# A change to a kernel

A Trainium2 kernel in Tile. Each change is traced through the code before it is run; then its result is given, and at the end why.

## The inputs

From the reference program:

~~~python
D_MODEL = 1024
BATCH = 1
SEQ = 256
DEPTH = 2
N_MIXERS = 3
D_PLE = 256
NORM_EPS = 1e-6
Q_BLOCK = 128
NEG_INF = -1e30
MLA_HEADS = 16
MLA_Q_RANK = 384
MLA_KV_RANK = 256
MLA_NOPE = 64
MLA_ROPE = 32
MLA_V = 64
ROPE_THETA = 10000.0
DIL_PATTERNS = ((128, 1), (512, 4), (2048, 16))
DIL_GROUPS = len(DIL_PATTERNS)
DIL_HEADS = 16
DIL_HEAD_DIM = 64
REL_BUCKETS = 32
REL_MAX_DIST = 2048
FOX_HEADS = 16
FOX_HEAD_DIM = 64
D_FF = -(-8 * D_MODEL // (3 * 256)) * 256
GRID_W = 64
CTX_LEN = 256
EPS = 1e-6
NEG_INF_2 = -1e30
DA_HEADS = 4
DA_HEAD_DIM = 64
DA_QK_WIDTH = DA_HEADS * 2 * DA_HEAD_DIM
DA_V_WIDTH = DA_HEADS * 2 * DA_HEAD_DIM
ROPE_AXIS = DA_HEAD_DIM // 2
ROPE_HALF = ROPE_AXIS // 2
SG_CHUNK = 128
SG_GROUPS = 4
SG_WIDTH = 512
SG_GROUP_DIM = SG_WIDTH // SG_GROUPS
NA_HEADS = 8
NA_HEAD_DIM = 64
NA_WIDTH = NA_HEADS * NA_HEAD_DIM
NA_ROWS_MAX = 8
NA_COLS = 16
N_BRANCH = 3
BRANCH_WIDTH = 512
OFF_KA = 0
OFF_VA = OFF_KA + DA_QK_WIDTH
OFF_KC = OFF_VA + DA_V_WIDTH
def setup_inputs(seed=0):
    out = dict(first_inputs(seed))
    for name, value in second_inputs(seed + 1).items():
        if name != "x":
            out[name + "_2"] = value
    return out
def setup_inputs(seed=0):
    import zlib
    import numpy as np
    out = dict(_drawn_inputs(seed))
    spreads = {}
    factors = {'b_ada_2': 4.078,
     'g_norm_mix_2': 8.0,
     'g_norm_ffn_2': 8.0,
     'da_lambda_2': 8.0,
     'da_subln_g_2': 8.0,
     'sg_ln_g_2': 8.0,
     'sg_ln_b_2': 8.0,
     'sg_b_2': 8.0,
     'na_rpb_2': 8.0,
     'moe_b_group_2': 8.0,
     'moe_b_router_2': 8.0,
     'g_final_2': 2.823}
    for name, (base, spread) in spreads.items():
        noise = np.random.default_rng([zlib.crc32(name.encode()), seed]).standard_normal(out[name].shape)
        drawn = base * np.exp(spread * noise) if base else spread * noise
        out[name] = jnp.asarray(drawn.astype(out[name].dtype))
    for name, factor in factors.items():
        out[name] = (out[name] * factor).astype(out[name].dtype)
    return out
~~~

## The kernel

This version passes the check below. Parts that the changes do not touch are left out, as marked.

~~~python
import math
import numpy as np
import concourse.bass as bass
import concourse.tile as tile
from concourse import mybir
F32 = mybir.dt.float32
F32R = mybir.dt.float32r
BF16 = mybir.dt.bfloat16
I32 = mybir.dt.int32
U32 = mybir.dt.uint32
AF = mybir.ActivationFunctionType
ALU = mybir.AluOpType
PSUM = bass.MemoryType.PSUM
D = 1024
S = 256
DFF = 2816
NEG = -1e30
NRAW = 4
NSPLIT = 3
NGB = 5
NEARLY = ((1, 3), (3, 2))
def t5_buckets():
    n = np.arange(256)
    nf = np.maximum(n.astype(np.float32), np.float32(1.0))
    large = 16 + (np.log(nf / np.float32(16)) / np.float32(math.log(2048 / 16)) * np.float32(16)).astype(np.int32)
    large = np.minimum(large, 31)
    return np.where(n < 16, n, large)
def build_consts():
    parts, off = [], {}
    def add(name, a):
        a = np.asarray(a, np.float32)
        full = np.zeros((128, a.shape[1]), np.float32)
        full[:a.shape[0]] = a
        off[name] = (sum(p.shape[1] for p in parts), a.shape[0], a.shape[1])
        parts.append(full)
# ... lines 36 to 47 left out
    add("acos", np.tile(np.cos(angs), (2, 1)))
    add("asin", np.tile(np.sin(angs), (2, 1)))
# ... lines 50 to 77 left out
FILL = dict(mla_end=5, ffn=([0] * 11, [0] * 11), ffn_end=(3, 3), ple_end=(3, 5), dil_end=8,
            dil=([0] * 9, [0] * 9, [1] * 5 + [0] * 4, [1] * 5 + [0] * 4))
CONSTS, COFF, CSPLIT = build_consts()
def build(nc, tc, I, O, stop=""):
    from contextlib import ExitStack, contextmanager
    ctx = ExitStack()
    V, A, T, G, SP = nc.vector, nc.scalar, nc.tensor, nc.gpsimd, nc.sync
    cpool = ctx.enter_context(tc.tile_pool(name="const", bufs=1))
    rpool = ctx.enter_context(tc.tile_pool(name="raw", bufs=NRAW))
    gpool = ctx.enter_context(tc.tile_pool(name="glob", bufs=1))
    tiny = ctx.enter_context(tc.tile_pool(name="tiny", bufs=4))
    cur = {}
    @contextmanager
    def phase(name, nblk, nsm, nrow=1, nraw=0, ring=0):
        with tc.tile_pool(name=name, bufs=1, reuse_waits="tile") as p:
            cur.update(pool=p, nblk=nblk, nsm=nsm, nrow=nrow, nraw=nraw, ring=ring, i=0)
            yield p
    bg = []
    def fill(n=1):
        while n and bg:
            if next(bg[0], bg) is bg:
                bg.pop(0)
            else:
                n -= 1
    class Weave:
        def __init__(self, gens, units, slots):
            self.g, self.r, self.a = list(gens), units / slots, 0.0
        def step(self):
            self.a += self.r
            while self.a >= 1 and self.g:
                self.a -= 1
                if next(self.g[0], self) is self:
                    self.g.pop(0)
        def finish(self):
            for g in self.g:
                for _ in g:
                    pass
            self.g = []
    def pipelined(n, stages, between=None):
        for s in range(n + len(stages) - 1):
            for j in reversed(range(len(stages))):
                if 0 <= s - j < n:
                    stages[j](s - j)
            if between:
                between()
    def run(gen):
        for _ in gen:
            pass
    def blk(shape, dt=F32, name="blk", glob=False):
        n = 1
        for d in shape[1:]:
            n *= d
        assert n <= 2048
        if glob:
            t = gpool.tile([128, 2048], dt, tag="g8", name=name, bufs=NGB)
        else:
            t = cur["pool"].tile([128, 2048], dt, tag="b8", name=name, bufs=cur["nblk"])
        v = t[:shape[0], :n]
        if len(shape) == 3:
            v = v.rearrange("p (a b) -> p a b", b=shape[2])
        elif len(shape) == 4:
            v = v.rearrange("p (a b c) -> p a b c", b=shape[2], c=shape[3])
        return v
    def small(n=512, dt=F32, name="small"):
        assert n <= 512
        t = cur["pool"].tile([128, 512], dt, tag="s2", name=name, bufs=cur["nsm"])
        return t[:, :n]
    mpool = ctx.enter_context(tc.tile_pool(name="mod", bufs=2))
    dpool = ctx.enter_context(tc.tile_pool(name="dram", bufs=1, space=bass.MemoryType.DRAM))
    pp = ctx.enter_context(tc.tile_pool(name="ps", bufs=1, space=PSUM))
    def ps_mm():
        return pp.tile([128, 512], F32, tag="mm", name="mm", bufs=4)
    def ps_tp():
        return pp.tile([128, 512], F32, tag="tp", name="tp", bufs=3)
    def ps_po():
        return pp.tile([128, 512], F32, tag="po", name="po", bufs=1)
    h = cpool.tile([128, 2, D], F32, name="h")
    for t in range(2):
        SP.dma_start(h[:, t], I["x"][0, t * 128:(t + 1) * 128, :])
    consts = cpool.tile([128, CSPLIT], F32, name="consts")
    SP.dma_start(consts[:, :128], I["consts"][:, :128])
    def const(name):
        o, r, w = COFF[name]
        return consts[:r, o:o + w]
    ident = const("ident")
    def dram(ap, offset, pattern):
        return bass.AP(tensor=ap.tensor, offset=ap.offset + offset, ap=pattern)
    NR = 101
    with tc.tile_pool(name="gin", bufs=1, reuse_waits="tile") as gp:
        grow = gp.tile([128, 128], F32, name="grow")
# ... lines 168 to 175 left out
        gcol = cpool.tile([128, 128], F32, name="gcol")
# ... lines 177 to 179 left out
    def load_raw(ap):
# ... lines 181 to 185 left out
        if i < NRAW:
            raw = rpool.tile([128, 2048], F32, tag="raw", name="raw")
        else:
            raw = cur["pool"].tile([128, 2048], F32, tag="raw2", name="raw2", bufs=cur["nraw"])
# ... lines 190 to 196 left out
    def load_exp(ap):
# ... lines 198 to 204 left out
        for a, tag in enumerate(("hi", "lo")):
            raw = gpool.tile([128, 1024], F32R, tag=tag, name=tag, bufs=NSPLIT)
# ... lines 207 to 210 left out
    class W:
        def __init__(self, ap, eng=None):
# ... lines 213 to 216 left out
            for k0 in range(0, kn, per):
                n = min(per, kn - k0)
                hi = gpool.tile([128, 1024], F32R, tag="hi", name="hi", bufs=NSPLIT)
                lo = gpool.tile([128, 1024], F32R, tag="lo", name="lo", bufs=NSPLIT)
# ... lines 221 to 225 left out
        def __call__(self, k, c0, c1):
            p = self.parts[k // self.per]
            return p[0][:, k % self.per, c0:c1], p[1][:, k % self.per, c0:c1]
    load_w = W
    def mm3(ps, l, r, first, last):
        (lh, ll), (rh, rl) = l, r
        T.matmul(ps, lhsT=lh, rhs=rh, start=first, stop=False)
        T.matmul(ps, lhsT=lh, rhs=rl, start=False, stop=False)
        T.matmul(ps, lhsT=ll, rhs=rh, start=False, stop=last)
    def rsqrt(ssq, n, inv_d):
        x = tiny.tile([128, n], F32, tag=f"rx{n}", name="rx")
        y = tiny.tile([128, n], F32, tag=f"ry{n}", name="ry")
        t = tiny.tile([128, n], F32, tag=f"rt{n}", name="rt")
        V.tensor_scalar(x, ssq, inv_d, 1e-6, op0=ALU.mult, op1=ALU.add)
        V.tensor_scalar(y.bitcast(I32), x.bitcast(I32), -0.5, 1597463007.0, op0=ALU.mult, op1=ALU.add)
        V.tensor_scalar(x, x, -0.5, None, op0=ALU.mult)
        for _ in range(3):
            V.tensor_tensor(t, y, y, op=ALU.mult)
            V.tensor_tensor(t, t, x, op=ALU.mult)
            V.scalar_tensor_tensor(y, t, 1.5, y, op0=ALU.add, op1=ALU.mult)
        return y
    def rsqrt2(s0, s1, inv_d):
        x, xm, y, t, b = (tiny.tile([128, 1], F32, tag=n, name=n, bufs=6) for n in ("qx", "qm", "qy", "qt", "qb"))
# ... lines 249 to 259 left out
    def sumsq_v(scr, src, acc):
        V.tensor_tensor_reduce(out=scr, in0=src, in1=src, scale=1.0, scalar=0.0, op0=ALU.mult, op1=ALU.add,
                               accum_out=acc)
    def sumsq_a(scr, src, acc):
        A.activation(scr, src, AF.Square, accum_out=acc)
# ... lines 265 to 286 left out
    def row_rstd(hv, scr):
        ss = tiny.tile([128, 2], F32, tag="ssr", name="ssr")
        for n in range(2):
            sumsq_a(scr[:, n * 512:(n + 1) * 512], hv[:, n * 512:(n + 1) * 512], ss[:, n:n + 1])
        return rsqrt2(ss[:, 0:1], ss[:, 1:2], 1.0 / D)
    def norm_tm(h, nt, rowv=None, glob=True):
        xn = blk([128, nt, D], name="xn", glob=glob)
        for t in range(nt):
            r = row_rstd(h[:, t], xn[:, t])
            for n in range(2):
                ns = slice(n * 512, n * 512 + 512)
                if rowv is None:
                    V.tensor_scalar(xn[:, t, ns], h[:, t, ns], r, None, op0=ALU.mult)
                else:
                    V.scalar_tensor_tensor(xn[:, t, ns], h[:, t, ns], r, rowv[:, ns], op0=ALU.mult, op1=ALU.mult)
        return xn
    def norm_to_fm(h, nt, gidx):
        xn = norm_tm(h, nt)
        xh = blk([128, 8, nt * 128], F32R, name="xh", glob=True)
        xl = blk([128, 8, nt * 128], F32R, name="xl", glob=True)
        to_fm(xn, 8, nt, xh, xl, lambda k: gcol[:, gidx * 8 + k:gidx * 8 + k + 1])
        return xh, xl
    def brow(ap, n):
        t = small(n, name="brow")
        tc.keep_in_program_order(SP.dma_start(t, dram(ap, 0, [[0, 128], [1, n]])))
        return t
    def bcast_row(ap, n):
        t = cur["pool"].tile([128, 1024], F32, tag="row", name="row", bufs=cur["nrow"])[:, :n]
        SP.dma_start(t, dram(ap, 0, [[0, 128], [1, n]]))
        return t
    def token_order(kq, nt):
        if kq:
            return [(kk, t) for t in range(nt) for kk in range(4)]
        return [(kk, t) for kk in range(4) for t in range(nt)]
    class OutProj:
        def __init__(self, kc, wtile, banks):
            self.kc, self.wtile, self.j = kc, wtile, 0
            self.ys = [[banks[0](), banks[1]()], [banks[2](), banks[3]()]]
        def mms(self, xs, w, k, t):
            l = tuple(x[:, k % 8, t * 128:(t + 1) * 128] for x in xs[k // 8])
            for n in range(2):
                mm3(self.ys[t][n], l, w(k % 2, n * 512, (n + 1) * 512), k == 0, k == self.kc - 1)
        def upto(self, xs, j1):
            for j in range(self.j, j1):
                w = self.wtile(j)
                order = [(kk, t) for t in range(2) for kk in range(2)] if 2 * j + 2 == self.kc else \
                    [(kk, t) for kk in range(2) for t in range(2)]
                for kk, t in order:
                    self.mms(xs, w, 2 * j + kk, t)
            self.j = j1
        def finish(self, grow_t, h):
            for t in range(2):
                ss = tiny.tile([128, 2], F32, tag="ssr", name="ssr")
# ... lines 340 to 350 left out
    def out_norm_residual(xs, kc, wtile, grow_t, h, then=None):
        o = OutProj(kc, wtile, (ps_mm, ps_mm, ps_mm, ps_po))
        o.upto(xs, kc // 2)
        more = then() if then else None
        o.finish(grow_t, h)
        return more
    late = {}
    def rope_tables():
        SP.dma_start(consts[:, 128:], I["consts"][:, 128:CSPLIT])
        posi = cpool.tile([128, 2], I32, name="posi")
        SP.dma_start(posi, I["positions"][0].rearrange("(t p) -> p t", p=128))
        posf = cpool.tile([128, 2], F32, name="posf")
        V.tensor_copy(posf, posi)
        ang = cpool.tile([128, 2, 16], F32, name="ang")
        for t in range(2):
            V.tensor_scalar(ang[:, t, :], const("inv"), posf[:, t:t + 1], None, op0=ALU.mult)
        red = cpool.tile([128, 2, 16], F32, name="red")
        nn = cpool.tile([128, 2, 16], F32, name="nn")
# ... lines 369 to 376 left out
        PI_ = 3.1415925
        sin = cpool.tile([128, 2, 16], F32, name="sin")
        cos = cpool.tile([128, 2, 16], F32, name="cos")
        V.tensor_scalar(cos, red, math.pi / 2, None, op0=ALU.add)
        V.tensor_scalar(nn, cos, math.pi, -2 * math.pi, op0=ALU.is_gt, op1=ALU.mult)
        V.tensor_tensor(cos, cos, nn, op=ALU.add)
# ... lines 383 to 387 left out
    def setup():
        condT = cpool.tile([128, 8, 36], F32, name="condT")
# ... lines 390 to 401 left out
        lsum = tiny.tile([128, 2, 2], F32, tag="lsum", name="lsum", bufs=1)
# ... lines 403 to 409 left out
        neglam = cpool.tile([128, 2], F32, name="neglam")
# ... lines 411 to 413 left out
        sublng = cpool.tile([128, 2], F32, name="sublng")
# ... lines 415 to 417 left out
        for l in range(2):
            nb = dpool.tile([128, 128], F32, name=f"nb{l}")
# ... lines 420 to 429 left out
    def mla_layer():
        j = 0
        with phase("mla", 7, 7) as mp:
# ... lines 433 to 445 left out
            kr0 = mp.tile([128, 2, 32], F32, name="kr0")
            for t in range(2):
                p0, p1 = pa[t]
                ss = tiny.tile([128, 3], F32, tag="ss3", name="ss3")
# ... lines 450 to 458 left out
            kr = mp.tile([128, 2, 32], F32, name="kr")
            t1 = mp.tile([128, 2, 16], F32, name="t1")
            t2 = mp.tile([128, 2, 16], F32, name="t2")
# ... lines 462 to 515 left out
            sums = mp.tile([128, 2, 16], F32, name="sums")
            cm = mp.tile([128, 384], F32, name="cm")
# ... lines 518 to 521 left out
            for hg in range(2):
# ... lines 523 to 532 left out
                def scores(h8):
# ... lines 534 to 537 left out
                    mx = tiny.tile([128, 2], F32, tag="mx", name="mx")
# ... lines 539 to 542 left out
                    nm = tiny.tile([128, 2], F32, tag="nm", name="nm")
                    V.tensor_scalar(nm, mx, -scale, None, op0=ALU.mult)
                    st[h8] = sm, nm
                def probs(h8):
                    hd = hg * 8 + h8
                    sm, nm = st[h8]
                    A.activation(sm[:, 0:128], sm[:, 0:128], AF.Exp, bias=nm[:, 0:1], scale=scale,
                                 accum_out=sums[:, 0, hd:hd + 1])
                    A.activation(sm[:, 128:384], sm[:, 128:384], AF.Exp, bias=nm[:, 1:2], scale=scale,
                                 accum_out=sums[:, 1, hd:hd + 1])
                    st[h8] = sm
                def turn(h8):
                    p = ps_tp()
                    for b in range(3):
                        T.transpose(p[:, b * 128:(b + 1) * 128], st[h8][:, b * 128:(b + 1) * 128], ident)
                    pT = small(384, name="pT")
                    (A.copy if h8 % 2 else V.tensor_copy)(pT, p[:, :384])
                    st[h8] = pT
                def values(h8):
# ... lines 562 to 569 left out
                    if oc == 3:
                        rs = tiny.tile([128, 2, 4], F32, tag="rs4", name="rs")
# ... lines 572 to 585 left out
    def dil_bias():
        gb = dpool.tile([48, 512], F32, name="gb")
# ... lines 588 to 599 left out
    def dil_layer():
        with phase("dil", 5, 5) as mp:
# ... lines 602 to 604 left out
            sums = mp.tile([128, 2, 16], F32, name="sums")
# ... lines 606 to 609 left out
            for qd in range(4):
                q, k_, v = (blk([128, 3, 2, 256], name=n) for n in ("q", "k", "v"))
                for g in range(3):
                    for c, dst in enumerate((q, k_, v)):
# ... lines 614 to 617 left out
                        for k0 in (0, 4):
                            for i in range(2):
                                for k in range(k0, k0 + 4):
# ... lines 621 to 625 left out
                                    mm3(ps[i][:, :256], l, r, k == 0, k == 7)
                        for i, p in enumerate(ps):
                            if c == 0:
                                A.activation(dst[:, g, i], p[:, :256], AF.Copy, scale=0.125)
# ... lines 630 to 634 left out
                for hh in range(4):
                    hd = qd * 4 + hh
                    r0, cc = (hh % 2) * 64, hh // 2
                    bias = mp.tile([128, 3, 256], F32, tag="bias", name="bias", bufs=2)
                    SP.dma_start(bias, dram(late["gbias"], hd * 512, [[1, 128], [16 * 512, 3], [1, 256]]))
                    s1 = mp.tile([128, 3, 256], F32, tag="s1", name="s1", bufs=2)
                    s0 = mp.tile([128, 3, 128], F32, tag="s0", name="s0", bufs=2)
                    mx = tiny.tile([128, 2, 3], F32, tag="mx6", name="mx6")
                    for g in range(3):
                        p = ps_tp()
                        T.matmul(p[:, 0:256], lhsT=q[r0:r0 + 64, g, cc, 128:256], rhs=k_[r0:r0 + 64, g, cc, :],
                                 start=True, stop=True)
# ... lines 647 to 652 left out
                    nm = tiny.tile([128, 2], F32, tag="nm", name="nm")
# ... lines 654 to 658 left out
                    for g in range(3):
                        p = ps_tp()
                        T.transpose(p[:, 0:128], s0[:, g], ident)
                        T.transpose(p[:, 128:256], s1[:, g, 0:128], ident)
# ... lines 663 to 669 left out
                    for g in range(3):
                        T.matmul(po[:, 1, hh], lhsT=pTs[g][:, 128:256], rhs=v[:, g, 0, hc_], start=g == 0, stop=False)
                        T.matmul(po[:, 1, hh], lhsT=pTs[g][:, 256:384], rhs=v[:, g, 1, hc_], start=False, stop=g == 2)
                if qd == 3:
                    op = OutProj(8, lambda i: load_w(wo[:, 2 * i:2 * i + 2, :]), (ps_mm,) * 4)
                    op.upto([(oh, ol)], 3)
                rs = tiny.tile([128, 2, 4], F32, tag="rs4", name="rs")
# ... lines 677 to 684 left out
    def ffn_layer(l):
        with phase(f"ffn{l}", 6, 8):
# ... lines 687 to 689 left out
            for c in range(11):
                gw = load_w(wi[:, :, c * 256:(c + 1) * 256], None if c else G)
                uw = load_w(wi[:, :, DFF + c * 256:DFF + (c + 1) * 256], None if c else G)
                fill(FILL["ffn"][l][c])
                ps = [ps_mm() for _ in range(2)]
                for i, w in enumerate((gw, uw)):
                    for k0 in (0, 4):
                        for cc in range(2):
                            for k in range(k0, k0 + 4):
                                mm3(ps[cc][:, i * 256:(i + 1) * 256], w(k, cc * 128, (cc + 1) * 128),
                                    (xh[:, k, :], xl[:, k, :]), k == 0, k == 7)
                for cc, p in enumerate(ps):
                    s = small(256, name="silu")
                    A.activation(s, p[:, 0:256], AF.Silu)
# ... lines 704 to 720 left out
            for n in range(2):
                for t in range(2):
                    p = ps_mm()
                    for k in range(2):
                        mm3(p, (ph[:, k, t * 128:(t + 1) * 128], pl[:, k, t * 128:(t + 1) * 128]),
# ... lines 726 to 729 left out
    def ple_layer(l, pr):
        with phase(f"ple{l}", 1, 8):
# ... lines 732 to 735 left out
            for n in range(2):
                ps = [ps_mm() for _ in range(2)]
                for kq in range(2):
                    w = load_w(wg[:, 4 * kq:4 * kq + 4, n * 512:(n + 1) * 512])
# ... lines 740 to 750 left out
    hc = cpool.tile([128, 2, D], F32, name="hc")
    def ht(t):
        return h[:, t, :] if t < 2 else hc[:, t - 2, :]
    class Ada:
        def __init__(self, l):
            self.l = l
            self.msb = mpool.tile([128, 512], F32, tag=f"msb{l}", name="msb", bufs=1)
            self.dm = dpool.tile([128, 512], F32, name=f"dm{l}")
            self.mod = mpool.tile([128, 4, 4, 6], F32, tag=f"mod{l}", name="mod", bufs=1)
            V.memset(self.msb, 0.0)
            for j in range(4):
                for cnd in range(2):
                    r = 32 * j + cnd
                    SP.dma_start(self.msb[r:r + 5:2], dram(I["b_ada_2"], l * 6144 + j * 512, [[2048, 3], [1, 512]]))
        def units(self):
            for c in range(3):
                p = ps_mm()
                for k in range(8):
                    rv, _, _ = load_raw(I["w_ada_2"][self.l, k * 128:(k + 1) * 128, c * 2048:(c + 1) * 2048])
# ... lines 770 to 775 left out
                if c < 2:
                    yield
            pt = ps_tp()
            for b in range(4):
                T.transpose(pt[:, b * 128:(b + 1) * 128], self.msb[:, b * 128:(b + 1) * 128], ident)
# ... lines 781 to 783 left out
        def cols(self, i):
            c, j = divmod(2 * i, 4)
            return self.mod[:, :, :, 2 * c:2 * c + 2].rearrange("p b j c -> p j b c")[:, j:j + 2]
        def row(self, dst, i, cnd, n0, n1):
            c, j = divmod(2 * i + n0, 4)
            SP.dma_start(dst.rearrange("p (n f) -> p n f", f=512),
                         dram(self.dm, (32 * j + 2 * c + cnd) * 512, [[0, 128], [32 * 512, n1 - n0], [1, 512]]))
    def mixer(l, ada):
# ... lines 792 to 794 left out
        W_ = nt * 128
        cols, row = ada.cols, ada.row
        acol = mpool.tile([128, 2, 4, 2], F32, tag="acol", name="acol")
        bcol = mpool.tile([128, 2, 4, 2], F32, tag="bcol", name="bcol")
        sc, sh = cols(1), cols(0)
        for j in range(2):
            gv = gcol[:, 64 + l * 8 + 4 * j:64 + l * 8 + 4 * j + 4][:, :, None].to_broadcast([128, 4, 2])
            V.scalar_tensor_tensor(acol[:, j], sc[:, j], 1.0, gv, op0=ALU.add, op1=ALU.mult)
            V.tensor_copy(bcol[:, j], sh[:, j])
        xn = [norm_tm(h, 2, glob=False), norm_tm(hc, 2, glob=False)]
        xh = [blk([128, 4, 512], F32R, name="xh", glob=True) for _ in range(2)]
        xl = [blk([128, 4, 512], F32R, name="xl", glob=True) for _ in range(2)]
        for k in range(8):
            p = ps_tp()
            for t in range(4):
                T.transpose(p[:, t * 128:(t + 1) * 128], xn[t // 2][:, t % 2, k * 128:(k + 1) * 128], ident)
# ... lines 811 to 821 left out
        def xs(k, c0, c1):
            return xh[k // 4][:, k % 4, c0:c1], xl[k // 4][:, k % 4, c0:c1]
        wi = I["w_in_2"][l].rearrange("(k p) f -> p k f", p=128)
        def proj_fm(c0, ntok, evac):
            for i in range(2):
                w = load_w(wi[:, :, c0 + i * 256:c0 + (i + 1) * 256])
                ps = [ps_mm() for _ in range(2)]
                for k0 in (0, 4):
                    for cc, p in enumerate(ps):
                        for k in range(k0, k0 + 4):
                            mm3(p[:, :ntok], w(k, cc * 128, cc * 128 + 128), xs(k, 0, ntok), k == 0, k == 7)
                        if k0:
                            evac(2 * i + cc, p)
                        yield
        def proj_tm(c0, ntile, evac):
            ps = [ps_mm() for _ in range(ntile)]
            for kq in range(2):
                w = load_w(wi[:, 4 * kq:4 * kq + 4, c0:c0 + 512])
                for kk in range(4):
                    k = 4 * kq + kk
                    for t in range(ntile):
                        mm3(ps[t], xs(k, t * 128, t * 128 + 128), w(kk, 0, 512), k == 0, k == 7)
                    if k == 7:
                        for t in range(ntile):
                            evac(t, ps[t])
                    yield
        nqt = nq * 128
        def roped(dst, scale):
            def ev(c, p):
                raw = small(256, name="rraw")
                A.activation(raw, p[:, 0:256], AF.Copy, scale=scale)
                pr = ps_tp()
                T.matmul(pr[:, 0:256], lhsT=const("perm"), rhs=raw, start=True, stop=True)
                t2 = small(256, name="rrot")
                V.tensor_tensor(t2, pr[:, 0:256], const("asin"), op=ALU.mult)
                G.tensor_tensor(raw, raw, const("acos"), op=ALU.mult)
                G.tensor_tensor(dst[:, c, 0:256], raw, t2, op=ALU.add)
                if dst.shape[2] > 256:
                    A.activation(dst[:, c, 256:512], p[:, 256:512], AF.Copy, scale=scale)
            return ev
        def transposed(p_sb, n, name):
            p = ps_tp()
            for b in range(n):
                T.transpose(p[:, b * 128:(b + 1) * 128], p_sb[:, b * 128:(b + 1) * 128], ident)
            pT = small(n * 128, name=name)
            return p, pT
# ... lines 868 to 885 left out
        XA = mybir.AxisListType.X
        st = {}
        def keys(t):
            return (0, 512) if t < 2 else (256, 256)
        def da_scores(i):
            t, hd = divmod(i, 4)
            k0, nk = keys(t)
            mx = tiny.tile([128, 2], F32, tag="mxa", name="mxa")
            ps = []
            for m in range(2):
                p = ps_mm()
                r = slice(m * 64, m * 64 + 64)
                T.matmul(p[:, :nk], lhsT=qa[r, hd, t * 128:(t + 1) * 128], rhs=ka[r, hd, k0:k0 + nk],
# ... lines 899 to 903 left out
        def da_probs(i):
# ... lines 905 to 907 left out
            sm = tiny.tile([128, 2], F32, tag="sma", name="sma")
# ... lines 909 to 916 left out
        def da_turn(i):
            nk = keys(i // 4)[1]
            pt, wT = transposed(st[i], nk // 128, "wT")
            A.copy(wT, pt[:, :nk])
            st[i] = wT
        def da_values(i):
# ... lines 923 to 934 left out
            ss = tiny.tile([128, 4], F32, tag="ss4", name="ss4")
# ... lines 936 to 946 left out
        for t in range(2):
            bias = rpool.tile([128, 2048], F32, tag="raw", name="nbias")
# ... lines 949 to 954 left out
        def na_scores(i):
            t, hd = divmod(i, 8)
            k0, nk = keys(t)
            r = slice((hd % 2) * 64, (hd % 2) * 64 + 64)
            p = ps_mm()
            T.matmul(p[:, :nk], lhsT=qc[r, hd // 2, t * 128:(t + 1) * 128], rhs=kc[r, hd // 2, k0:k0 + nk],
                     start=True, stop=True)
            mx = tiny.tile([128, 2], F32, tag="mxc", name="mxc")
# ... lines 963 to 976 left out
        def na_probs(i):
            t, hd = divmod(i, 8)
            mx, e, src = st[i]
            if hd == 0:
                st["sums", t] = tiny.tile([128, 8], F32, tag="sm8", name="sm8")
            A.activation(e, src, AF.Exp, bias=mx[:, 1:2], accum_out=st["sums", t][:, hd:hd + 1])
            st[i] = e
        def na_turn(i):
            nk = keys(i // 8)[1]
            pt, wT = transposed(st[i], nk // 128, "wT")
            A.copy(wT, pt[:, :nk])
            st[i] = wT
# ... lines 989 to 1009 left out
        SP.dma_start(sgw.rearrange("p (g q) -> p g q", q=128), I["sg_w_2"][l].rearrange("g p q -> p g q"))
        pt = ps_tp()
        for b in range(4):
            T.transpose(pt[:, b * 128:(b + 1) * 128], sgw[:, b * 128:(b + 1) * 128], ident)
        V.tensor_copy(sgT, pt)
        mv = tiny.tile([128, 4, 2], F32, tag="mv", name="mv")
        for t in range(nq):
            st = tiny.tile([128, 6], F32, tag="st", name="st")
# ... lines 1018 to 1020 left out
        for t in range(nq):
            V.tensor_scalar(vv[:, t], vv[:, t], mv[:, t, 0:1], r[:, t:t + 1], op0=ALU.subtract, op1=ALU.mult)
            G.tensor_tensor(vv[:, t], vv[:, t], lng, op=ALU.mult)
            G.tensor_tensor(vv[:, t], vv[:, t], lnb, op=ALU.add)
            p = ps_tp()
            for g in range(4):
                gs = slice(g * 128, g * 128 + 128)
# ... lines 1028 to 1034 left out
        for i, y in ((0, ya), (2, yc), (1, yb)):
# ... lines 1036 to 1039 left out
            for c2 in range(0, 8, 2):
                gates = {}
                if i or c2 >= 4:
                    g0 = 4096 + i * 1024 + c2 * 128
                    wg = load_w(wi[:, :, g0:g0 + 256])
                    ps = [ps_mm() for _ in range(2)]
                    for k0 in (0, 4):
                        for cc, p in enumerate(ps):
                            for k in range(k0, k0 + 4):
                                mm3(p[:, :nqt], wg(k, cc * 128, cc * 128 + 128), xs(k, 0, nqt), k == 0, k == 7)
                    for cc, p in enumerate(ps):
                        gates[c2 + cc] = small(nqt, name="sg")
                        A.activation(gates[c2 + cc], p[:, :nqt], AF.Tanh, scale=0.5)
                w = load_w(wb[:, :, c2 * 128:c2 * 128 + 256])
                for c in (c2, c2 + 1):
                    sg = gates.get(c, sg0[:, c % 4])
                    p = ps_mm()
                    for k in range(4):
                        mm3(p[:, :nqt], w(k, c % 2 * 128, c % 2 * 128 + 128), (yh[:, k], yl[:, k]), k == 0, k == 3)
# ... lines 1059 to 1075 left out
        for u in range(nq // 2):
            banks = (ps_tp, ps_tp, ps_tp, ps_po) if 2 * u + 2 < nq else (ps_mm,) * 4
            gr = []
            for n in range(2):
# ... lines 1080 to 1102 left out
    tok = cpool.tile([128, 264], F32, name="tok")
    trib = cpool.tile([128, 128], BF16, name="trib")
    onesb = cpool.tile([128, 128], BF16, name="onesb")
    V.memset(onesb, 1.0)
    XA = mybir.AxisListType.X
    class Router:
        def __init__(self, l, ada):
# ... lines 1110 to 1122 left out
            sc, sh = ada.cols(4), ada.cols(3)
            p = ps_tp()
            for k in range(8):
                T.matmul(p[:nc_, 0:36], lhsT=sh[:, k // 4, k % 4, :nc_], rhs=wr[:, k, :], start=k == 0, stop=k == 7)
            A.copy(s2[:nc_], p[:nc_, 0:36])
            p = ps_tp()
            for c in range(nc_):
                T.matmul(p[:, c * 36:c * 36 + 36], lhsT=ident[:nc_, c:c + 1].to_broadcast([nc_, 128]), rhs=s2[:nc_],
# ... lines 1131 to 1148 left out
        def norm(self, u):
            ss = tiny.tile([128, 2, 2], F32, tag="ssm", name="ssm")
            for t in range(2):
                for n in range(2):
                    sumsq_a(small(name="sq"), ht(2 * u + t)[:, n * 512:(n + 1) * 512], ss[:, n, t:t + 1])
            V.tensor_tensor(ss[:, 0], ss[:, 0], ss[:, 1], op=ALU.add)
            self.rs.append(rsqrt(ss[:, 0], 2, 1.0 / D))
        def logits(self, u):
            hT = self.hT
            self.ps[u] = [ps_mm(), ps_mm()] if 2 * u + 2 == self.nt else [ps_po(), ps_tp()]
            for t in range(2):
                x = ht(2 * u + t)
                for n in range(2):
                    p = ps_tp()
                    for j in range(4):
                        c0 = n * 512 + j * 128
# ... lines 1165 to 1169 left out
        def scaled(self, u):
            for t in range(2):
                V.scalar_tensor_tensor(self.L[:, 2 * u + t], self.ps[u][t][:, 0:36], self.rs[u][:, t:t + 1],
                                       self.bc[u], op0=ALU.mult, op1=ALU.add)
        def modulate(self, u):
# ... lines 1175 to 1177 left out
            for t in range(2):
                for n in range(2):
                    E = V if last and n == 0 else G
# ... lines 1181 to 1189 left out
    def moe(l, row, rt):
# ... lines 1191 to 1205 left out
        tiles, ntile = {}, 0
        def exp_ap(n):
            P, m = divmod(n, 12)
            w, per = ((wg, 4), (wu, 4), (wd, 2))[m // 4]
            kq, i = divmod(m % 4, 2)
            return w[2 * P + i, kq * per * 128:(kq + 1) * per * 128, :].rearrange("(a p k) f -> p a k f", a=2, p=128)
        for j, n in enumerate(early):
            ap = exp_ap(n)
            if j < 2:
# ... lines 1215 to 1219 left out
        def next_tile():
            nonlocal ntile
            ntile += 1
            return tiles.pop(ntile - 1, None) or load_exp(exp_ap(ntile - 1))
        at = 0
        def tt(n):
            nonlocal at
            v = tok[:, at:at + nt * n]
            at += nt * n
            return v.rearrange("p (t n) -> p t n", n=n) if n > 1 else v
# ... lines 1230 to 1238 left out
        V.tensor_reduce(gi, c4, axis=XA, op=ALU.min)
        A.activation(d4, d4, AF.Exp)
        V.tensor_reduce(gs, d4, axis=XA, op=ALU.add)
# ... lines 1242 to 1270 left out
        V.tensor_tensor(mb, ohe[0], ohe[1], op=ALU.add)
        pr = ps_tp()
        prv = pr[:, :nt * 32].rearrange("p (t e) -> p t e", e=32)
        for t in range(nt):
# ... lines 1275 to 1280 left out
        V.scalar_tensor_tensor(d12, e12, 64.0, rk, op0=ALU.mult, op1=ALU.add)
        V.tensor_scalar(rk, rk, 64.0, 100000.0, op0=ALU.is_ge, op1=ALU.mult)
        V.tensor_tensor(d12, d12, rk, op=ALU.add)
        pc = ps_tp()
        for t in range(nt):
            T.matmul(pc[:, 0:32], lhsT=onesb, rhs=mb[:, t], start=t == 0, stop=t == nt - 1)
        cmax = tiny.tile([128, 1], F32, tag="cmax", name="cmax", bufs=1)
        V.tensor_reduce(cmax, pc[:, 0:32], axis=XA, op=ALU.max)
        flag = tiny.tile([1, 1], I32, tag="flag", name="flag", bufs=1)
        V.tensor_scalar(flag, cmax[0:1], 64.0, None, op0=ALU.is_gt)
        wov = tt(2)
        V.tensor_scalar(wov, rk, 0.0, None, op0=ALU.is_gt)
        V.tensor_tensor(wov, wov, w12, op=ALU.mult)
        NT = nt * 128
        state = {}
        def pe(ins):
            return tc.keep_in_program_order(ins)
        def onehots(qd):
            nonlocal noh
            dq = tiny.tile([128, nt, 2], F32, tag=f"dq{nt}", name="dq")
# ... lines 1301 to 1310 left out
        def gather(qd, kks):
            xq, oh = state[qd]
            for kk in kks:
                p = ps_tp()
                for j in range(2):
                    ks = slice((2 * kk + j) * 128, (2 * kk + j + 1) * 128)
                    for t in range(nt):
                        for i, part in enumerate((xhi, xlo)):
                            pe(T.matmul(p[:, j * 256:(j + 1) * 256], lhsT=part[t // 2][:, t % 2, ks], rhs=oh[t],
                                     start=t == 0 and i == 0, stop=t == nt - 1 and i == 1))
                A.copy(xq[:, 2 * kk:2 * kk + 2, :], p.rearrange("p (a b) -> p a b", b=256))
        def slots(P):
            sid = tiny.tile([128, 1], F32, tag="sid", name="sid")
            V.tensor_scalar(sid, const("slot")[:, 0:1], 128.0 * P, None, op0=ALU.add)
            oht = ohts[:, P % 4, :NT]
            o1 = small(NT, name="o1t")
            ws = tiny.tile([128, 2], F32, tag="ws", name="ws")
# ... lines 1328 to 1332 left out
            wsum = tiny.tile([128, 1], F32, tag="wsum", name="wsum")
            V.tensor_tensor(wsum, ws[:, 0:1], ws[:, 1:2], op=ALU.add)
            return oht, wsum
        def ex(p, kn, lhs, width):
            per = 2048 // width
            for kq in range(kn // per):
                rv = [next_tile() for _ in range(2)]
                for kk in range(per):
                    k = kq * per + kk
                    for n in range(width // 512):
                        for i in range(2):
                            pe(T.matmul(p[n][64 * i:64 * i + 64, :], lhsT=lhs(k, i),
                                     rhs=rv[i][kk][:, n * 512:(n + 1) * 512], start=k == 0, stop=k == kn - 1))
        units = [(t, n) for t in range(nt) for n in range(2)]
        ws_ = slice(0, 512), slice(512, 1024)
        def summed(p, parts, t, n, first, last):
            for j, (oht, y) in enumerate(parts):
                for i in range(2):
                    pe(T.matmul(p, lhsT=oht[:, t * 128:(t + 1) * 128], rhs=y[:, i, ws_[n]], start=first and j + i == 0,
                             stop=last and i == 1 and j == len(parts) - 1))
        def added(p, t, n, eng):
            tmp = small(name="res")
            V.tensor_tensor(tmp, p, gts[:, t // 2, ws_[n]], op=ALU.mult)
            hs = ht(t)[:, ws_[n]]
            eng.tensor_tensor(hs, hs, tmp, op=ALU.add)
        def combine(parts, us):
            for t, n in us:
                p = ps_tp()
                summed(p, parts, t, n, True, True)
                added(p, t, n, G)
        onehots(0)
        gather(0, range(4))
        tk = tt(4).rearrange("p t c -> p (t c)")
        tv = tk.rearrange("p (k s t) -> p s k t", k=2, s=2)
        for j, src in enumerate((d12, w12)):
            V.tensor_copy(tv[:, j], src.rearrange("p t k -> p k t"))
        p = ps_tp()
        pe(T.transpose(p[:4 * nt, :128], tk, ident))
        tkT = small(128, name="tkT")
        A.copy(tkT[:4 * nt], p[:4 * nt, :128])
        drows = dpool.tile([4 * nt, 128], F32, name=f"rows{l}")
        A.dma_start(drows, tkT[:4 * nt])
        cut = 5 * len(units) // 8
        done, now, open_ = [], [], []
        for P in range(16):
            qd, odd = divmod(P, 2)
            xq = state[qd][0]
            def xcols(k, i):
                c = (odd * 2 + i) * 64
                return xq[:, k, c:c + 64]
            pg, pu = ps_mm(), ps_mm()
            ex([pg], 8, xcols, 512)
            sl = small(name="silu")
# ... lines 1386 to 1394 left out
            if odd:
                if qd < 7:
                    gather(qd + 1, (0, 1))
            elif done:
                combine(done, units[:cut])
            p = ps_tp()
            for b in range(4):
                pe(T.transpose(p[:, b * 128:(b + 1) * 128], sl[:, b * 128:(b + 1) * 128], ident))
            hT = small(name="hT")
            A.copy(hT, p)
            if odd:
                if qd < 7:
                    gather(qd + 1, (2, 3))
                else:
                    for j, (t, n) in enumerate(units[:4]):
                        open_.append(ps_tp() if j < 3 else ps_po())
                        summed(open_[-1], now, t, n, True, False)
            elif done:
                combine(done, units[cut:])
            py = [ps_mm(), ps_mm()]
            ex(py, 4, lambda k, i: hT[:, k * 128 + i * 64:k * 128 + i * 64 + 64], 1024)
            if P == 0:
                for u in range(nt // 2):
                    row(gts[:, u], 5, u, 0, 2)
                ohts = blk([128, 4, 512], F32R, name="ohts")
                oht, wsum = slots(P)
            y = blk([128, 2, D], F32R, name="y", glob=True)
            for n in range(2):
                A.activation(y[:, 0, ws_[n]], py[n], AF.Copy, scale=wsum)
                V.scalar_tensor_tensor(y[:, 1, ws_[n]], py[n], wsum, y[:, 0, ws_[n]].bitcast(F32), op0=ALU.mult,
                                       op1=ALU.subtract)
            now.append((oht, y))
            if odd:
                done, now = now, []
        for j, (t, n) in enumerate(units):
            if j < 4:
                summed(open_[j], done[1:], t, n, False, True)
                added(open_[j], t, n, V)
            else:
                p = ps_mm()
                summed(p, done, t, n, True, True)
                added(p, t, n, V)
        ecnt = tiny.tile([128, 1], F32, tag="ecnt", name="ecnt", bufs=1)
        fv = nc.values_load(flag, min_val=0, max_val=1)
        with tc.If(fv > 0):
            V.memset(ecnt, 0.0)
            xT = []
            for u in range(nt // 2):
                x = blk([128, 2, D], name="xo", glob=True)
                V.tensor_tensor(x, xhi[u].bitcast(F32), xlo[u].bitcast(F32), op=ALU.add)
                xT.append(blk([128, 8, 256], name="xoT", glob=True))
                for kk in range(4):
                    p = ps_tp()
                    for j in range(2):
                        for t in range(2):
                            T.transpose(p[:, j * 256 + t * 128:j * 256 + t * 128 + 128],
                                        x[:, t, (2 * kk + j) * 128:(2 * kk + j + 1) * 128], ident)
                    V.tensor_copy(xT[u][:, 2 * kk:2 * kk + 2, :], p.rearrange("p (a b) -> p a b", b=256))
            with tc.For_i(0, 32, 1) as ei:
                def wt(w, k0, n):
                    if n == 4:
                        raw = rpool.tile([128, 2048], F32, tag="raw", name="raw")
                    else:
                        raw = gpool.tile([128, 1024], F32R, tag=("hi", "lo")[k0 % 2], name="rawd", bufs=NSPLIT).bitcast(F32)
                    src = w[bass.ds(ei, 1), k0 * 128:(k0 + n) * 128, :]
                    if n == 4:
                        SP.dma_start(raw.rearrange("p (a k f) -> p a k f", a=2, k=2),
                                     src.rearrange("o (a p k) f -> p (o a) k f", a=2, p=128))
                    else:
                        SP.dma_start(raw.rearrange("p (a b) -> p a b", a=n), src.rearrange("o (k p) f -> p (o k) f", p=128))
                    return raw.rearrange("p (a b) -> p a b", a=n)
                ew = []
                for w, n, m in ((wg, 4, 2), (wu, 4, 2), (wd, 1, 4)):
                    ew.append([wt(w, n * j, n) for j in range(m)])
                for t in range(nt):
                    pgu = [ps_mm(), ps_mm()]
                    for i in range(2):
                        for k in range(8):
                            T.matmul(pgu[i], lhsT=xT[t // 2][:, k, (t % 2) * 128:(t % 2) * 128 + 128],
                                     rhs=ew[i][k // 4][:, k % 4, :], start=k == 0, stop=k == 7)
                    sl = small(name="osl")
                    A.activation(sl, pgu[0], AF.Silu)
                    V.tensor_tensor(sl, sl, pgu[1], op=ALU.mult)
                    p = ps_tp()
                    for b in range(4):
                        T.transpose(p[:, b * 128:(b + 1) * 128], sl[:, b * 128:(b + 1) * 128], ident)
                    hT = small(name="ohT")
                    V.tensor_copy(hT, p)
                    wc = tiny.tile([128, 2], F32, tag="wc", name="wc")
                    V.tensor_scalar(wc, e12[:, t], ecnt, None, op0=ALU.is_equal)
                    V.tensor_tensor(wc, wc, wov[:, t], op=ALU.mult)
                    wc1 = tiny.tile([128, 1], F32, tag="wc1", name="wc1")
                    V.tensor_tensor(wc1, wc[:, 0:1], wc[:, 1:2], op=ALU.add)
                    for n in range(2):
                        ns = slice(n * 512, n * 512 + 512)
                        p = ps_mm()
                        for k in range(4):
                            T.matmul(p, lhsT=hT[:, k * 128:(k + 1) * 128], rhs=ew[2][k][:, 0, ns],
                                     start=k == 0, stop=k == 3)
                        tmp = small(name="ores")
                        V.scalar_tensor_tensor(tmp, p, wc1, gts[:, t // 2, ns], op0=ALU.mult, op1=ALU.mult)
                        V.tensor_tensor(ht(t)[:, ns], ht(t)[:, ns], tmp, op=ALU.add)
                V.tensor_scalar(ecnt, ecnt, 1.0, None, op0=ALU.add)
    def final_norm():
        gf = [brow(I["g_final_2"][n * 512:(n + 1) * 512], 512) for n in range(2)]
        xn = blk([128, 2, D], name="xn", glob=True)
        for t in range(2):
            r = row_rstd(h[:, t], xn[:, t])
            for n in range(2):
                ns = slice(n * 512, n * 512 + 512)
                V.scalar_tensor_tensor(xn[:, t, ns], h[:, t, ns], r, gf[n], op0=ALU.mult, op1=ALU.mult)
            SP.dma_start(O[t * 128:(t + 1) * 128, :], xn[:, t])
    def finish():
        SP.dma_start(O.rearrange("(t p) d -> p t d", p=128), h)
        ctx.close()
    adas = []
    def before_ada():
        setup()
        adas.extend(Ada(l) for l in range(2))
        bg.extend(a.units() for a in adas)
        late["gbias"] = dil_bias()
        next(late["gbias"])
        tri = small(128, name="tri")
        SP.dma_start(tri, I["consts"][:, COFF["tri"][0]:COFF["tri"][0] + 128])
        V.tensor_copy(trib, tri)
        SP.dma_start(hc, I["ctx_2"][0].rearrange("(t p) d -> p t d", p=128))
# ... lines 1521 to 1556 left out
_INS = ['x', 'p', 'positions', 'norm_g', 'ffn_w_in', 'ffn_w_out', 'ple_w_proj', 'ple_w_gate', 'rel_bias', 'mla_w_a',
# ... lines 1558 to 1562 left out
def kernel(**inputs):
    import concourse.bacc as _bacc
    from concourse.bass_utils import run_bass_kernel_spmd as _run
    nc = _bacc.Bacc("TRN2", target_bir_lowering=False, num_devices=1)
    arrays, aps = {}, {}
    for name in _INS + ["consts"]:
        a = CONSTS if name == "consts" else np.ascontiguousarray(inputs[name])
        arrays[f"in_{name}_dram"] = a
        aps[name] = nc.dram_tensor(f"in_{name}_dram", a.shape, mybir.dt.from_np(a.dtype), kind="ExternalInput").ap()
    out = nc.dram_tensor("out_0_dram", (S, D), F32, kind="ExternalOutput").ap()
# ... lines 1573 to 1577 left out
~~~

## The check

Each version is built for the chip and then run in the instruction-level simulator with its race detector on. The run must end, and the outputs must be finite and agree with the reference within bounds. A version can fail by a data race, a semaphore race, a deadlock, NaN or inf, wrong values, a read of memory that it has not written, or a refusal by the build. The simulator fills memory that was never written with NaN and refuses most reads of bytes that still belong to an earlier tile. Tile gives a tile its slot at its first write; tiles of one tag take their slots in the order in which the code first writes them, while other ready work may be reordered; a deadlock over slots is found when the kernel is built.

## Change 1, to the kernel above

~~~diff
--- before.py
+++ after.py
@@ -1426,16 +1426,9 @@
             now.append((oht, y))
             if odd:
                 done, now = now, []
-        for j, (t, n) in enumerate(units):
-            if j < 4:
-                summed(open_[j], done[1:], t, n, False, True)
-                added(open_[j], t, n, V)
-            else:
-                p = ps_mm()
-                summed(p, done, t, n, True, True)
-                added(p, t, n, V)
+            if P == 2:
+                fv = nc.values_load(flag, min_val=0, max_val=1)
         ecnt = tiny.tile([128, 1], F32, tag="ecnt", name="ecnt", bufs=1)
-        fv = nc.values_load(flag, min_val=0, max_val=1)
         with tc.If(fv > 0):
             V.memset(ecnt, 0.0)
             xT = []
@@ -1444,7 +1437,7 @@
                 V.tensor_tensor(x, xhi[u].bitcast(F32), xlo[u].bitcast(F32), op=ALU.add)
                 xT.append(blk([128, 8, 256], name="xoT", glob=True))
                 for kk in range(4):
-                    p = ps_tp()
+                    p = ps_mm()
                     for j in range(2):
                         for t in range(2):
                             T.transpose(p[:, j * 256 + t * 128:j * 256 + t * 128 + 128],
@@ -1475,7 +1468,7 @@
                     sl = small(name="osl")
                     A.activation(sl, pgu[0], AF.Silu)
                     V.tensor_tensor(sl, sl, pgu[1], op=ALU.mult)
-                    p = ps_tp()
+                    p = ps_mm()
                     for b in range(4):
                         T.transpose(p[:, b * 128:(b + 1) * 128], sl[:, b * 128:(b + 1) * 128], ident)
                     hT = small(name="ohT")
@@ -1495,6 +1488,14 @@
                         V.scalar_tensor_tensor(tmp, p, wc1, gts[:, t // 2, ns], op0=ALU.mult, op1=ALU.mult)
                         V.tensor_tensor(ht(t)[:, ns], ht(t)[:, ns], tmp, op=ALU.add)
                 V.tensor_scalar(ecnt, ecnt, 1.0, None, op0=ALU.add)
+        for j, (t, n) in enumerate(units):
+            if j < 4:
+                summed(open_[j], done[1:], t, n, False, True)
+                added(open_[j], t, n, V)
+            else:
+                p = ps_mm()
+                summed(p, done, t, n, True, True)
+                added(p, t, n, V)
     def final_norm():
         gf = [brow(I["g_final_2"][n * 512:(n + 1) * 512], 512) for n in range(2)]
         xn = blk([128, 2, D], name="xn", glob=True)
~~~

### Trace

1. The diff, in order.
 - The closing `units` loop (reads `open_`, `done`, `ohts`, `gts`; writes `h`/`hc`) leaves its place before the `If`.
 - `nc.values_load(flag, ...)` moves into the expert loop at `P == 2`.
 - Two transpose targets inside the `If` change from tag `tp` to tag `mm`.
 - The closing loop returns after the `If`, outside it.

2. Flag. `V.tensor_scalar(flag, cmax[0:1], 64.0, ...)` is printed well before `for P in range(16)`. The load at P=2 therefore has a written source; the tag is `flag`, bufs=1, with one tile per call. P reaches 2 once, so `fv` is bound once per layer. Could the register value be stale or overwritten before the `If`? The printed stretch from P=2 to P=15 has Python loops and static slices only, and no other register load. `flag` depends on `cmax`, `pc` and `mb`, none of which needs expert output, so waiting on it at P=2 forms no cycle.

3. What is open across the `If`. At P=15, odd with qd=7, `now` holds P14. `open_.append(ps_tp() if j < 3 else ps_po())` takes tp, tp, tp, po: all 3 `tp` slots and the single `po` slot. Each gets `summed(open_[-1], now, t, n, True, False)`. Their last read is now `added` after the `If`. Any `ps_tp()` inside would have no free slot. The printed block's two former `ps_tp()` calls are both `ps_mm()`, and no other tp or po allocation is printed there.

4. `mm` count, 4 slots. At P=15 `py` takes 2, read by the `A.activation` and `V.scalar_tensor_tensor` pair, then free. In the xT build each p is filled by four 128-column transposes (512 fp32, one bank) and copied out: one live at a time. In the loop, `pgu` takes 2, p for the transposes is a third, and each down-projection p comes after `sl` has consumed `pgu`. Trips t=0, t=1 and the last repeat this with peak 3 or 4. After the `If`, nt=4 takes one `mm` per unit for j=4..7; nt=2 has four units and takes none. It closes by count.

5. Accumulation bits. Could transposes or `start=True` matmuls in the `If` clear bits of the open sums? The Trainium skill's PSUM page limits the clear to one 2 KiB bank and its written quadrants. Every `open_` tile keeps its own bank while live, and the inner work sits in `mm` banks. The later `summed(open_[j], done[1:], ..., False, True)` has start False and adds P15 onto P14. `done` is [P14, P15] after the last trip, so `done[1:]` is P15; j>=4 sums both. No term is lost or doubled.

6. Tag `g8`, NGB=5. y of P14 and P15 now stay live through the `If`; y of P12 and P13 were consumed by `combine` at P=14. That leaves at most 3 slots. For nt=4 the block first writes x0, xT0, x1, xT1. x0 is done after its eight pairs of transposes, so xT1 can take its slot: peak xT0, x1, xT1 = 3. For nt=2 it needs 2. Is there another live `g8` tile, such as `xhi` or `xlo`? Their allocation is not printed. With nt=4 they are four blocks if each spans two token tiles; four plus the two y tiles alive at an odd P would be 6 > 5, so all four cannot be global in the passing code. A mixed placement, with one pair global, is not excluded, and it would starve xT0. This stays open but unsupported.

7. Other tags. `ohts` is one non-global block; `slots(P)` writes its columns P%4, last at P=15, and the `If` writes none of it, so P14 and P15 one-hots survive. `gts` is only read. `small` tiles in the block are transient, and no `s2` tile is carried over it. The `raw`, `hi` and `lo` tiles of P=15 feed matmuls issued before the `If`, so their release does not depend on the moved loop.

8. Residual. Both the overflow path and `added` do read-modify-write of `ht(t)`. G's adds from `combine`, V's adds inside and V's adds after are in traced order on the same tile, and Tile orders them. The sum is unchanged except for rounding order. If the branch is skipped, `open_` and y are untouched.

9. Engine legality. The fp32 transposes to `mm` write the same [128, 512] F32 shape as `tp`; VectorE copies from PSUM. `V.tensor_tensor(sl, sl, pgu[1])` still has one PSUM input. No new operand kind appears.

10. Weighing. The riskiest new condition is y of P14 and P15 held while xo and xoT take `g8`; it closes on 5 - 2 = 3 with x0 released before xT1, subject to the unseen placement of `xhi` and `xlo`. The PSUM hazard of the held banks is closed by `p = ps_mm()`. The forecast is a pass, with a slot deadlock as the remaining danger.

Verdict before the run: it passes the check (chance of passing: 75 in 100).

### Result

The version deadlocked.

~~~text
DeadlockException: Deadlock detected!
Tile sid_21080 (needed by I-21081, InstTensorScalarPtr from kernel.py::1324) is waiting for a slot of tag 'sid' (without tag= or offset=, a tile's tag is its name) of pool 'tiny' (bufs=4); all of that tag's slots are held by sid_20573, sid_20612, sid_20765, sid_20929.
Tile xo_16720 (needed by I-16718, BassTileConditionalBlock from kernel.py::1432) is waiting for a slot of tag 'g8' of pool 'glob' (bufs=5); only 2 of that tag's slots are held (by y_16591, y_16712), but this control-flow block can't start until as many are free as its body uses.
If the tiles on a line above must be live at the same time, raise bufs= for their tag or give some of them another tag.
  line 1574, in kernel: with tile.TileContext(nc) as tc:
~~~

## Trying a fix

The second Tile line names the fault: the block of `tc.If(fv > 0)` (I-16718) waits for tag `g8` of pool `glob`, bufs=5, with 2 slots held by y_16591 and y_16712. Those are y of P14 and P15; the change moved their last readers, the `summed` calls of the closing loop, behind the `If`. Three slots remain, but for nt=4 the body makes four `g8` tiles: `xo` and `xoT` in each of two trips. Entry needs the body's use free in advance, so step 6's reuse of x0 by xT1 does not help. The `sid` line is likely later work stuck behind this. The body must fit three slots. One `xo` for both trips does that, since its data dies after its transposes; raising NGB would cost space, and moving the loop back would undo the change.

~~~diff
--- before.py
+++ after.py
@@ -1433,6 +1433,6 @@
             V.memset(ecnt, 0.0)
             xT = []
+            x = blk([128, 2, D], name="xo", glob=True)
             for u in range(nt // 2):
-                x = blk([128, 2, D], name="xo", glob=True)
                 V.tensor_tensor(x, xhi[u].bitcast(F32), xlo[u].bitcast(F32), op=ALU.add)
                 xT.append(blk([128, 8, 256], name="xoT", glob=True))
~~~

The body now makes one `xo` and two `xoT` tiles for nt=4, exactly the 5 - 2 = 3 free slots; nt=2 needs two. The second write of `x` waits for the first trip's transposes, which Tile orders as accesses to one tile. The fit has no slack, and another tag's entry count could have been hidden: `mm` needs at most 4 with none carried over, and `tp` and `po` are unused inside. A pass is likely. Chance of passing: 82 in 100.

The patched version passed the check.

The run confirms that three `g8` tiles in the body fit beside the two y tiles; the patched version was not run on a chip. It does not settle the count used for admission or the part played by `sid`. The patch cures the fault for the check and keeps the whole change. It gives up an overlap inside the `If`: filling the second `x` waits for the first trip's transposes. No other printed place needs mending.

## Why change 1 failed

The rule is that a Tile `If` is scheduled as one discrete unit: it needs its slots free at entry, so a release that would come inside the body cannot help to admit it. A reader that has to come after the block cannot free a slot for it either. That the count ignores reuse is inferred from the message and the fit of the patch. Before the change, the closing loop stood ahead of the `If`, so both y tiles could be released first and the four tiles fitted.

On a chip. The build stops while the instructions are being ordered, so no program exists and nothing reaches a chip.

The trace in hindsight. Step 6 went wrong. It found the two y tiles and three free slots, then wrote "x0 is done after its eight pairs of transposes, so xT1 can take its slot: peak xT0, x1, xT1 = 3". It assumed that reuse inside the body counts towards admitting the block, without checking how a conditional block gets its slots. That margin should have been treated as a deadlock.

The step's worry about `xhi` and `xlo` was misplaced: the message lists only two y tiles as holders. Step 10 repeated the error with "it closes on 5 - 2 = 3 with x0 released before xT1".

Step 4 also reasoned by peak for `mm`. Its result stands for another reason: no printed `mm` tile is held across the block. Step 3 was right that the open sums take all `tp` and `po` slots.

To carry over. When a tag's tiles stay live across a Tile `If` whose body does not use them, as when their last reader moves from before the block to after it, count the tiles of that tag that the body makes, without credit for reuse inside the body but never more than `bufs`, and compare with `bufs` minus the tiles held across the block. The cap is inferred: in the first kernel, which passes, the body makes more than three `tp` tiles and `tp` has `bufs=3`.
